# A change to a kernel

A Trainium2 kernel in raw Bass. Each change is traced through the code before it is run; then its result is given, and at the end why.

## The inputs

From the reference program:

~~~python
D_MODEL = 1024
BATCH = 1
SEQ = 512
DEPTH = 2
DA_HEADS = 8
DA_HEAD_DIM = 64
DA_WIDTH = DA_HEADS * 2 * DA_HEAD_DIM
SSD_WIDTH = D_MODEL
SSD_HEAD_DIM = 64
SSD_HEADS = SSD_WIDTH // SSD_HEAD_DIM
SSD_GROUPS = 2
SSD_STATE = 128
SSD_CONV = 4
SSD_CHUNK = 128
SSD_CONV_DIM = SSD_WIDTH + 2 * SSD_GROUPS * SSD_STATE
SW_HEADS = 16
SW_KV_HEADS = 2
SW_GQ = SW_HEADS // SW_KV_HEADS
SW_HEAD_DIM = 64
SW_WIDTH = SW_HEADS * SW_HEAD_DIM
SW_KV_WIDTH = SW_KV_HEADS * SW_HEAD_DIM
WINDOW = 128
Q_BLOCK = 128
EPS = 1e-5
N_EVEN = (DEPTH + 1) // 2
N_ODD = DEPTH // 2
EVEN_IN = 4 * DA_WIDTH + SSD_WIDTH + SSD_CONV_DIM + SSD_HEADS
EVEN_SPLITS = [DA_WIDTH, 2 * DA_WIDTH, 3 * DA_WIDTH, 4 * DA_WIDTH,
               4 * DA_WIDTH + SSD_WIDTH, 4 * DA_WIDTH + SSD_WIDTH + SSD_CONV_DIM]
ODD_IN = 2 * SW_WIDTH + 2 * SW_KV_WIDTH
ODD_SPLITS = [SW_WIDTH, SW_WIDTH + SW_KV_WIDTH, SW_WIDTH + 2 * SW_KV_WIDTH]
DEPTH_2 = 1
HEAD_DIM = 64
SB_HEADS = 4
DSA_HEADS = 4
NSA_HEADS = 4
def setup_inputs(seed=0):
    out = dict(first_inputs(seed))
    for name, value in second_inputs(seed + 1).items():
        if name != "x":
            out[name + "_2"] = value
    return out
def setup_inputs(seed=0):
    import zlib
    import numpy as np
    out = dict(_drawn_inputs(seed))
    spreads = {}
    factors = {'conv_b_a': 2.788,
     'ssd_norm_a': 3.955,
     'lambda_q1_a': 8.0,
     'lambda_k1_a': 8.0,
     'lambda_k2_a': 2.8,
     'subln_a': 6.812,
     'norm_c': 7.126,
     'b_in_c': 4.336,
     'cmp_pos_k_2': 8.0,
     'cmp_pos_v_2': 3.475,
     'norm_mem_q_2': 8.0,
     'norm_mem_kv_2': 6.816,
     'sinks_c': 4.913,
     'norm_ffn_2': 8.0}
    for name, (base, spread) in spreads.items():
        noise = np.random.default_rng([zlib.crc32(name.encode()), seed]).standard_normal(out[name].shape)
        drawn = base * np.exp(spread * noise) if base else spread * noise
        out[name] = __import__('jax').numpy.asarray(drawn.astype(out[name].dtype))
    for name, factor in factors.items():
        out[name] = (out[name] * factor).astype(out[name].dtype)
    return out
~~~

## The kernel

This version passes the check below. Parts that the changes do not touch are left out, as marked.

~~~python
import math
from contextlib import ExitStack
import concourse.bass as bass
import numpy as np
from concourse import mybir
F32 = mybir.dt.float32
F32R = mybir.dt.float32r
ALU = mybir.AluOpType
ACT = mybir.ActivationFunctionType
AXX = mybir.AxisListType.X
P = 128
D = 1024
S = 512
NT = S // P
KD = D // P
# ... lines 16 to 23 left out
NFF = FF // P
N_CMP = 31
EPS_A = 1e-5
# ... lines 27 to 40 left out
for _n, _w in [("norm_a", 8), ("norm_c", 8), ("norm_mix", 8), ("norm_mem_q", 8), ("norm_mem_kv", 8),
# ... lines 42 to 47 left out
_at = 0
for _n, _w in [("dt_bias", 16), ("a_log", 16), ("d_skip", 16), ("sinks", 16), ("lq1", 64), ("lk1", 64),
               ("lq2", 64), ("lk2", 64), ("bv", 128)]:
# ... lines 51 to 57 stand in the diff
_at = 0
for _n, _c in STAGES:
    START[_n] = _at
    _at += _c
N_UNITS = _at
def build(nc, w_dram, x_dram, mem_dram, const_dram, cols_dram, rows_dram, big_dram, out_dram):
    ctx = ExitStack()
    with ctx:
# ... lines 66 to 78 left out
        LINE = 512
# ... lines 80 to 85 left out
        ARENA = take(26624, LINE)
        arena = at("arena", [P, 26624], F32, ARENA)
        raw = sb("raw", [P, RAW, UNIT], LINE)
        x = sb("x", [P, NT, D], LINE)
        scr = sb("scr", [P, 4096], LINE)
        big_row = sb("big_row", [P, D], LINE)
# ... lines 92 to 95 left out
        ps = ctx.enter_context(nc.psum_tensor("ps", [P, 8, 512], F32))
# ... lines 97 to 116 left out
        def part(a, shape):
            n = 1
            for d in shape:
                n *= d
            v = arena[:, a:a + n]
            if len(shape) == 2:
                return v.rearrange("p (a b) -> p a b", a=shape[0])
            return v
# ... lines 125 to 139 left out
        def stream(sp, n_cut):
            end = min(cut_before[0] + n_cut + RAW, N_UNITS)
            for u in range(issued[0], end):
                if u >= RAW:
                    sp.wait_ge(lo_ready, u - RAW + 1)
                sp.dma_start(raw[:, u % RAW, :], w_dram[u]).then_inc(raw_loaded[u % RAW], 16)
            issued[0] = max(issued[0], end)
        first_unit = [0]
        def cut_high(act, u):
# ... lines 149 to 151 left out
            act.activation(cut_hi[:, u % CUT, :], raw[:, u % RAW, :], ACT.Copy).then_inc(hi_ready, 1)
        def cut_low(eng, u):
            eng.wait_ge(hi_ready, u + 1)
            eng.tensor_tensor(cut_lo[:, u % CUT, :], raw[:, u % RAW, :], cut_hi[:, u % CUT, :].bitcast(F32),
                              ALU.subtract).then_inc(lo_ready, 1)
# ... lines 157 to 163 left out
        def run(*parts):
            n_cut = sum(p.cuts for p in parts)
            with nc.Block() as block:
                @block.sync
                def _(sp):
                    for s in old_sems:
                        sp.sem_clear(s)
# ... lines 171 to 201 left out
        class Part:
            cuts = 0
            def sync(self, sp):
                pass
            def store(self, sp):
                pass
            def pe(self, pe):
                pass
            def act(self, act):
                pass
            def dve(self, dve):
                pass
# ... lines 214 to 217 left out
        const_loaded, x_loaded, small_loaded, big_loaded = (
            sem("const_loaded"), lasting_sem("x_loaded"), sem("small_loaded"), lasting_sem("big_loaded"))
# ... lines 220 to 223 left out
        class Setup(Part):
            def sync(self, sp):
                for t in range(NT):
                    sp.dma_start(x[:, t, :], x_dram[t * P:(t + 1) * P, :]).then_inc(x_tile[t], 16)
            def act(self, act):
                act.dma_start(consts[:, 0:P], const_dram[:, 0:P]).then_inc(const_loaded, 16)
                act.dma_start(cols[:, :], cols_dram).then_inc(small_loaded, 16)
                act.dma_start(rows[:, :], rows_dram.partition_broadcast(P)).then_inc(small_loaded, 16)
            def pe(self, pe):
                pe.wait_ge(const_loaded, 16)
            def dve(self, dve):
                dve.memset(neg_half, -0.5).then_inc(setup_chain, 1)
            def pool(self, pool):
                pool.wait_ge(setup_chain, 1)
        class Lambda(Part):
            def act(self, act):
                act.wait_ge(lam_dots, 2)
                act.activation(small[:, 334:336], small[:, 332:334], ACT.Exp).then_inc(lam_exps, 1)
                act.activation(small[:, 336:352], row("a_log"), ACT.Exp).then_inc(lam_exps, 1)
                act.wait_ge(tables_loaded, 16)
            def dve(self, dve):
                dve.wait_ge(small_loaded, 32)
                dve.tensor_tensor(scr[:, 0:64], row("lq1"), row("lk1"), ALU.mult).then_inc(setup_chain, 1)
                dve.tensor_tensor(scr[:, 64:128], row("lq2"), row("lk2"), ALU.mult).then_inc(setup_chain, 1)
                dve.wait_ge(setup_chain, 3)
                dve.tensor_reduce(small[:, 332:333], scr[:, 0:64], AXX, ALU.add).then_inc(lam_dots, 1)
                dve.tensor_reduce(small[:, 333:334], scr[:, 64:128], AXX, ALU.add).then_inc(lam_dots, 1)
# ... lines 251 to 259 left out
        class Norm(Part):
# ... lines 261 to 269 left out
            def act(self, act):
# ... lines 271 to 282 left out
                for k in range(KD):
                    act.wait_ge(self.turned, k + 1)
                    act.activation(h_hi[:, k, 0:self.n_tok], ps[:, k, 0:self.n_tok], ACT.Copy,
                                   scale=col(self.gain, k)).then_inc(self.out_hi, 1)
# ... lines 287 to 298 left out
            def dve(self, dve):
# ... lines 300 to 311 left out
                for k in range(KD):
                    dve.wait_ge(self.out_hi, k + 1)
                    dve.scalar_tensor_tensor(h_lo[:, k, 0:self.n_tok], ps[:, k, 0:self.n_tok], col(self.gain, k),
                                             h_hi[:, k, 0:self.n_tok].bitcast(F32), ALU.mult, ALU.subtract)\
                       .then_inc(self.out_lo, 1)
# ... lines 317 to 321 left out
            def pe(self, pe):
                if self.after:
                    pe.wait_ge(*self.after.banks_read())
                for t in range(self.nt):
                    pe.wait_ge(self.scaled, t + 1)
                    for k in range(KD):
                        last = pe.transpose(ps[:, k, t * P:(t + 1) * P], self.xs[:, t, k * P:(k + 1) * P], ident)
                        if t == self.nt - 1:
                            last.then_inc(self.turned, 1)
        class Projection(Part):
            def __init__(self, tag, stage, jobs, outs, nt=NT, banks=(0, 1, 2, 3, 4, 5, 6, 7), norm=None, low="dve", beside=None):
                self.done, self.out_act, self.out_dve = sem(tag + "_done"), sem(tag + "_out_act"), sem(tag + "_out_dve")
# ... lines 334 to 351 left out
            def emptied(self, pe, i):
                j = i - len(self.banks)
                if j >= 0:
                    who = self.outs[j][0]
                    n = sum(o[0] == who for o in self.outs[:j + 1])
                    pe.wait_ge(self.out_act if who == "act" else self.out_dve, n)
            def pe(self, pe):
                u, i, n_tok = self.u0, 0, self.nt * P
                for job in self.jobs:
                    if job[0] == "F":
                        self.emptied(pe, i)
                        w = unit(pe, u)
                        for k in range(KD):
                            if self.norm and i == 0:
                                pe.wait_ge(self.norm.out_lo, k + 1)
# ... lines 367 to 395 left out
            def act(self, act):
                for f in range(self.n + 1):
                    if f < self.n:
                        cut_high(act, self.u0 + f + 1)
                    for i, (who, what, dst, arg) in enumerate(self.outs):
# ... lines 401 to 404 left out
                        if what == "copy":
                            act.activation(dst, bank, ACT.Copy, scale=arg).then_inc(self.out_act, 1)
                        elif what == "silu":
                            act.activation(dst, bank, ACT.Silu).then_inc(self.out_act, 1)
                        elif what == "tanh":
                            act.activation(dst, bank, ACT.Tanh, scale=arg).then_inc(self.out_act, 1)
# ... lines 411 to 445 left out
        class Combine(Part):
# ... lines 447 to 453 left out
            def act(self, act):
                for k in range(1, self.nk):
                    cut_high(act, self.u0 + k)
            def pe(self, pe):
# ... lines 458 to 461 left out
                for k, b in order:
                    t, half = b // 2, b % 2
# ... lines 464 to 475 left out
            def dve(self, dve):
                for k in range(1, self.nk):
                    cut_low(dve, self.u0 + k)
                if self.x_back:
                    dve.wait_ge(x_loaded, self.x_back)
                for t in range(NT):
                    for half in range(2):
                        b = 2 * t + half
                        xv = x[:, t, half * 512:(half + 1) * 512]
                        dve.wait_ge(self.done, b + 1)
                        dve.tensor_tensor(xv, ps[:, b, :], xv, ALU.add).then_inc(self.out_dve, 1)
                        if self.after:
                            self.after.beside(dve, t, half)
# ... lines 489 to 492 left out
        class Turn(Part):
# ... lines 494 to 498 left out
            def pe(self, pe):
                for k in range(self.nk):
                    for t in range(NT):
                        last = pe.transpose(ps[:, k, t * P:(t + 1) * P], self.src(t, k), ident)
                    last.then_inc(self.turned, 1)
            def silus(self, act):
                self.silus_issued = True
                for k in range(self.nk):
                    act.activation(self.gate(k), self.gate(k), ACT.Silu).then_inc(self.silued, 1)
            def act(self, act):
                if self.gate and not self.silus_issued:
                    self.silus(act)
                for k in range(self.nk):
                    if self.gate:
                        act.wait_ge(self.gated, k + 1)
                        act.activation(self.dst(k)[0], self.gate(k), ACT.Copy).then_inc(self.out_hi, 1)
                    else:
                        act.wait_ge(self.turned, k + 1)
                        act.activation(self.dst(k)[0], ps[:, k, :], ACT.Copy, scale=self.gain(k))\
                           .then_inc(self.out_hi, 1)
            def dve(self, dve):
                for k in range(self.nk):
                    if self.gate:
                        dve.wait_ge(self.turned, k + 1)
                        dve.wait_ge(self.silued, k + 1)
                        dve.scalar_tensor_tensor(self.gate(k), ps[:, k, :], self.gain(k), self.gate(k),
                                                 ALU.mult, ALU.mult).then_inc(self.gated, 1)
                    else:
                        dve.wait_ge(self.out_hi, k + 1)
                        dve.scalar_tensor_tensor(self.dst(k)[1], ps[:, k, :], self.gain(k),
                                                 self.dst(k)[0].bitcast(F32), ALU.mult, ALU.subtract)\
                           .then_inc(self.out_lo, 1)
            def pool(self, pool):
                for k in range(self.nk if self.gate else 0):
                    pool.wait_ge(self.out_hi, k + 1)
                    pool.tensor_tensor(self.dst(k)[1], self.gate(k), self.dst(k)[0].bitcast(F32),
                                       ALU.subtract).then_inc(self.out_lo, 1)
            def banks_read(self):
                return (self.gated, self.nk) if self.gate else (self.out_lo, self.nk)
        def attend(tag, units, maps=1, fill=None, squares=None, lead=None):
# ... lines 539 to 549 left out
            def pe_turns(step):
                return first_turn(step + 1) - first_turn(step) if fill else 0
# ... lines 552 to 557 left out
            scored, maxed, expd, mixed, turned, pT_out, valued, out_done, dve_chain, esunk, squared = (
                sem(tag + "_" + m) for m in names)
# ... lines 560 to 571 left out
            with nc.Block() as block:
# ... lines 573 to 584 left out
                def _(pe):
# ... lines 586 to 588 left out
                    for step in range(n + LAG):
# ... lines 590 to 598 left out
                        if 2 <= step < n + 2:
# ... lines 600 to 606 left out
                            last.then_inc(turned, 1)
# ... lines 608 to 620 left out
                def _(act):
# ... lines 622 to 624 left out
                    for step in range(n + (LAG + 2 if squares else 2)):
# ... lines 626 to 639 left out
                        if 2 <= step < n + 2:
                            i, u = step - 2, units[step - 2]
                            nb = len(u["v"])
                            act.wait_ge(turned, i + 1)
# ... lines 644 to 657 left out
                def _(dve):
# ... lines 659 to 669 left out
                    for step in range(n + LAG + 1):
# ... lines 671 to 687 left out
                        if step < n:
                            i, u = step, units[step]
                            dve.wait_ge(scored, i + 1)
                            if i >= NP:
                                dve.wait_ge(turned, i - NP + 1)
# ... lines 693 to 719 left out
        def attend_pairs(tag, units, width, fill=None, lead=None):
# ... lines 721 to 731 left out
            def pe_turns(step, half):
                k = first_turn(step + 1) - first_turn(step) if fill else 0
                return (k + 1) // 2 if half == 0 else k // 2
            names = ["scored", "maxed", "expd", "turned", "pT_out", "valued", "out", "chain", "esink"]
            scored, maxed, expd, turned, pT_out, valued, out_done, dve_chain, esunk = (
                sem(tag + "_" + m) for m in names)
# ... lines 738 to 750 left out
            with nc.Block() as block:
# ... lines 752 to 763 left out
                def _(pe):
# ... lines 765 to 767 left out
                    for step in range(n + LAG):
# ... lines 769 to 775 left out
                        for g, heads_g in enumerate(groups):
# ... lines 777 to 789 left out
                            if 2 <= step < n + 2:
# ... lines 791 to 798 left out
                                last.then_inc(turned, 1)
# ... lines 800 to 805 left out
                def _(act):
# ... lines 807 to 809 left out
                    for step in range(n + 2):
                        for _ in range(turns(step)):
                            next(filler, None)
                        for g, heads_g in enumerate(groups):
                            if 2 <= step:
                                i, u = step - 2, units[step - 2]
                                w = u["w"]
                                act.wait_ge(turned, ng * i + g + 1)
# ... lines 818 to 842 left out
                def _(dve):
# ... lines 844 to 848 left out
                    if lead:
                        next(beside)
# ... lines 851 to 854 left out
                    for step in range(n + LAG + 1):
                        if step > LAG:
# ... lines 857 to 865 left out
                            if u.get("add"):
                                for m in range(2):
                                    half = u["out"][:, m * 64:m * 64 + 64]
                                    last = dve.scalar_tensor_tensor(half, ps[:, 5, m * 64:m * 64 + 64],
                                                                    stat(RDEN, i, m), half, ALU.mult, ALU.add)
# ... lines 871 to 875 left out
                        if step < n:
                            i, u = step, units[step]
                            dve.wait_ge(scored, i + 1)
                            if i >= NP:
                                dve.wait_ge(turned, ng * (i - NP) + ng)
# ... lines 881 to 890 left out
                        for _ in range(turns(step)):
                            next(filler, None)
                        for _ in range(beside_turns(step)):
                            next(beside, None)
# ... lines 895 to 902 left out
        Q, K, V, G, Z, XBC = 0, 4096, 8192, 12288, 16384, 20480
        qT, kT, gT = part(Q, [8, S]), part(K, [8, S]), part(G, [8, S])
        v_tok, z_tok = part(V, [NT, D]), part(Z, [NT, D])
        xbc = part(XBC, [12, S])
        dt_T = small[:, 400:912]
        jobs = [("F",)] * 16 + [("T", 512, 2)] * 4 + [("F",)]
        outs = [("act" if j % 2 == 0 else "dve", "copy", qT[:, j, :], 0.125 * 2.0 ** (j + 1)) for j in range(8)]
        outs += [("act" if j % 2 == 0 else "dve", "copy", kT[:, j, :], 1.0) for j in range(8)]
        for tok, what in ((v_tok, "copy"), (z_tok, "silu")):
            for c in range(2):
                for t in range(NT):
                    who = "act" if what == "silu" or t % 2 == 0 else "dve"
                    outs.append((who, what, tok[:, t, c * 512:(c + 1) * 512], 1.0))
        outs += [("dve", "copy", dt_T[:, :], 1.0)]
        norm_a = Norm("norm_a", x, NT, EPS_A, "norm_a", part(G, [NT, D]), lambda t: (x_tile[t], 16), first=0, tables=True)
        run(Setup(), norm_a, Projection("in_a", "in_a", jobs, outs, norm=norm_a), Lambda())
# ... lines 919 to 926 stand in the diff
                w = (t + 1) * P
                units.append(dict(q=[token(qT[m * 64:m * 64 + 64, h, :], t) for m in range(2)],
# ... lines 929 to 932 left out
        attend("da", units, maps=2, fill=fill_a, squares=lambda i: ss[:, i % NT * 8 + i // NT:i % NT * 8 + i // NT + 1])
# ... lines 934 to 936 left out
        sl_mean, sl_rooted, sl_scaled, silu_done = (
            sem(m) for m in ("sl_mean", "sl_rooted", "sl_scaled", "silu_done"))
# ... lines 939 to 956 stand in the diff
                pool.wait_ge(sl_mean, 1)
# ... lines 958 to 963 stand in the diff
                eng.tensor_tensor(ya_t, ya_t, rs[:, t * 8:t * 8 + 8].unsqueeze(2).broadcast_to([P, 8, P]),
                                  ALU.mult).then_inc(sl_scaled, 1)
# ... lines 966 to 983 left out
        gate_a = gT
        turn_a = Turn("ya", lambda t, k: y_a[:, t, k * P:(k + 1) * P], lambda k: (h_hi[:, k, :], h_lo[:, k, :]), 8,
                      lambda k: subln8, lambda k: gate_a[:, k, :])
# ... lines 987 to 1008 stand in the diff
                              xs_tok[:, t, :].rearrange("p (h d) -> p h d", h=SSD_H),
                              dtv[:, t * 16:(t + 1) * 16].unsqueeze(2).broadcast_to([P, SSD_H, SSD_P]),
# ... lines 1011 to 1017 left out
        turned_x, xs_out_act, xs_out_dve, decay_sums, decays_ready, cb_done, cb_masked, xdt_ready = (
            sem(m) for m in ("turned_x", "xs_out_act", "xs_out_dve", "decay_sums", "decays_ready", "cb_done",
                             "cb_masked", "xdt_ready"))
        def xs_dst(i):
# ... lines 1022 to 1036 stand in the diff
                        else:
# ... lines 1038 to 1044 stand in the diff
                for i in range(8):
                    c, g = i // 2, i % 2
# ... lines 1047 to 1063 stand in the diff
                                      ps[:, 6 + i, :].rearrange("p (i l) -> p i l", i=4),
                                      const("tri_le").unsqueeze(1).broadcast_to([P, 4, P]), ALU.mult)\
                       .then_inc(cb_masked, 1)
                dve.wait_ge(xs_out_act, 4)
                dve.wait_ge(xs_out_dve, 4)
                for t in range(NT - 1):
                    times_dt(dve, t, xdt_ready)
            def pool(self, pool):
# ... lines 1072 to 1080 stand in the diff
                             "st_done", "st_out", "y_out", "ssd_chain"))
        def per_head(a):
            return a.unsqueeze(2).broadcast_to([P, 8, SSD_P])
        def heads(a):
            return a.rearrange("p (h d) -> p h d", h=8)
# ... lines 1086 to 1113 stand in the diff
                        pe.wait_ge(st_out, i - 1)
                        pe.matmul(ps[:, 5, :], xbc[:, 10 + g, c * P:(c + 1) * P], state[:, g, :],
                                  start=True, stop=True)
# ... lines 1117 to 1121 left out
                    if i >= 2:
                        pe.wait_ge(y_out, i - 1)
                    for j in range(8):
                        h = g * 8 + j
# ... lines 1126 to 1131 stand in the diff
                    pe.matmul(ps[:, 6, :], b_tok[:, c, g * P:(g + 1) * P], xdd[i % 2], start=True, stop=True)\
                      .then_inc(st_done, 1)
            def act(self, act):
                for i in range(8):
                    for half in range(2):
                        act.wait_ge(segs_done, 2 * i + half + 1)
# ... lines 1138 to 1154 stand in the diff
                    if 1 <= i < 7:
                        pool.wait_ge(segs_done, 2 * i)
                        make_dstr(pool, i + 1)
                    if i >= 2:
                        pool.wait_ge(st_done, i - 1)
                    pool.tensor_tensor(heads(xdd[i % 2]), heads(xdt[:, c, g * 512:(g + 1) * 512]),
                                       per_head(decays[:, 64 + hs.start:64 + hs.stop]), ALU.mult)\
                        .then_inc(xdd_ready, 1)
                    pool.tensor_tensor(heads(y_b[:, c, g * 512:(g + 1) * 512]),
# ... lines 1164 to 1169 stand in the diff
                    links[0] += 1
                    ins.then_inc(ssd_chain, 1)
                    dve.wait_ge(ssd_chain, links[0])
                def mix(i):
                    dve.wait_ge(segs_exp, 2 * i + 2)
                    dve.tensor_tensor(exps[i % 2], exps[i % 2], cbm[:, i:i + 1, :].broadcast_to([P, 8, P]), ALU.mult)\
                       .then_inc(mixed_s, 1)
                dve.wait_ge(decays_ready, 1)
                dve.wait_ge(cb_masked, 2)
                mix(0)
                for i in range(8):
# ... lines 1181 to 1184 left out
                    y = y_b[:, c, g * 512:(g + 1) * 512]
                    tmp = arena[:, TMP:TMP + 512]
                    if c > 0:
                        dve.wait_ge(y_done, i + 1)
# ... lines 1189 to 1194 left out
                    dve.wait_ge(y_done, i + 1)
                    dve.tensor_tensor(y, ps[:, 4 + 3 * (i % 2), :], y, ALU.add).then_inc(y_out, 1)
                    if c > 0:
# ... lines 1198 to 1200 left out
                        dve.tensor_tensor(state[:, g, :], ps[:, 6, :], state[:, g, :], ALU.add).then_inc(st_out, 1)
                    else:
                        dve.wait_ge(st_done, i + 1)
                        dve.tensor_copy(state[:, g, :], ps[:, 6, :]).then_inc(st_out, 1)
                    dve.wait_ge(y_out, i + 1)
                    dve.tensor_tensor(y, y, z_tok[:, c, g * 512:(g + 1) * 512], ALU.mult).then_inc(z_scaled, 1)
# ... lines 1207 to 1223 stand in the diff
                       .then_inc(gs_scaled, 1)
            def act(self, act):
                act.wait_ge(gs_rooted, 1)
                for i in range(5, 8):
                    act.activation(groups_b[:, i, :], groups_b[:, i, :], ACT.Copy, scale=rs[:, i:i + 1])\
                       .then_inc(gs_scaled_act, 1)
# ... lines 1230 to 1237 stand in the diff
        out_a = Combine("out_a", "out_a", lambda k: (h_hi[:, k, :], h_lo[:, k, :]) if k < 8
                        else (yb[0][:, k - 8, :], yb[1][:, k - 8, :]), 16, x_back=16, before=turn_b)
        norm_c = Norm("norm_c", x, NT, EPS_A, "norm_c", part(12288, [NT, D]), out_a.ready,
                      first=START["in_c"], after=out_a)
        qT, kT, v_tok = part(0, [8, S]), part(4096, [2, S]), part(5120, [NT, P])
        gT, o_tok = part(5632, [8, S]), part(9728, [NT, D])
        jobs = [("F",)] * 10 + [("T", 128, 8)]
# ... lines 1245 to 1251 stand in the diff
                            banks=(6, 7), low="pool")
        units = []
# ... lines 1254 to 1268 left out
        turn_c = Turn("oc", lambda t, k: o_tok[:, t, k * P:(k + 1) * P], lambda k: (h_hi[:, k, :], h_lo[:, k, :]), 8,
                      gate=lambda k: gT[:, k, :])
        out_c = Combine("out_c", "out_c", lambda k: (h_hi[:, k, :], h_lo[:, k, :]), 8, before=turn_c)
        class RowNorm(Part):
            def __init__(self, tag, eps, after, loads, store=False):
                self.squared, self.mean, self.rooted, self.scaled = (
                    sem(tag + m) for m in ("_squared", "_mean", "_rooted", "_scaled"))
                self.eps, self.storing, self.before, self.loads = eps, store, after, loads
                after.after = self
            def act(self, act):
                for t in range(NT):
                    act.wait_ge(*self.before.ready(t))
                    act.activation(scr[:, t * D:(t + 1) * D], x[:, t, :], ACT.Square, scale=D ** -0.5,
                                   accum_out=ss[:, 32 + t:33 + t])\
                       .then_inc(self.squared, 1)
# ... lines 1284 to 1288 left out
            def scale(self, dve, t):
                dve.wait_ge(self.rooted, t + 1)
                dve.scalar_tensor_tensor(x[:, t, :], x[:, t, :], rs[:, 32 + t:33 + t], big_row[:, :],
# ... lines 1292 to 1296 left out
            def beside(self, dve, t, half):
                if t == 0:
                    dve.wait_ge(big_loaded, self.loads)
                elif half == 0:
# ... lines 1301 to 1303 left out
            def dve(self, dve):
                self.add_eps(dve, NT - 1)
                self.scale(dve, NT - 1)
            def store(self, sp):
                if self.storing:
                    for t in range(NT):
                        sp.wait_ge(self.scaled, t + 1)
                        sp.dma_start(out_dram[t * P:(t + 1) * P, :], x[:, t, :]).then_inc(stored, 16)
                    sp.wait_ge(stored, 16 * NT)
        class TwoNorms(Norm):
# ... lines 1314 to 1318 left out
            def weigh(self, eng, t):
                eng.wait_ge(*self.ready(t))
                eng.tensor_tensor(self.xs[:, t, :], x[:, t, :], big_row[:, :], ALU.mult).then_inc(self.weighted, 1)
            def act(self, act):
                for t in range(NT):
                    act.wait_ge(*self.ready(t))
                    act.activation(scr[:, t * D:(t + 1) * D], x[:, t, :], ACT.Square, scale=D ** -0.5,
# ... lines 1326 to 1329 left out
                    act.activation(scr[:, t * D:(t + 1) * D], self.xs[:, t, :], ACT.Square, scale=D ** -0.5,
# ... lines 1331 to 1333 left out
                for k in range(KD):
                    act.wait_ge(self.turned, k + 1)
                    act.activation(h_hi[:, k, :], ps[:, k, :], ACT.Copy, scale=col(self.gain, k))\
                       .then_inc(self.out_hi, 1)
# ... lines 1338 to 1355 left out
            def beside(self, dve, t, half):
                if t == 0 and half == 0:
                    dve.wait_ge(big_loaded, 16)
# ... lines 1359 to 1364 left out
            def dve(self, dve):
                self.mix(dve, NT - 1)
                self.scale(dve, NT - 1)
                cut_low(dve, self.first)
                for k in range(KD):
                    dve.wait_ge(self.out_hi, k + 1)
                    dve.scalar_tensor_tensor(h_lo[:, k, :], ps[:, k, :], col(self.gain, k),
                                             h_hi[:, k, :].bitcast(F32), ALU.mult, ALU.subtract)\
                       .then_inc(self.out_lo, 1)
# ... lines 1374 to 1388 left out
        outs = []
# ... lines 1390 to 1411 left out
        with nc.Block() as block:
# ... lines 1413 to 1473 left out
            def _(act):
                filler = fill_m2.act(act)
                def log_term(h):
# ... lines 1477 to 1479 left out
                    for b in range(NT):
                        act.wait_ge(sb_nabs, 4 * h + b + 1)
                        act.activation(nab[:, b, b * P:S], nab[:, b, b * P:S], ACT.Exp, scale=-1.0).then_inc(sb_exp, 1)
# ... lines 1483 to 1488 left out
                for h in range(4):
# ... lines 1490 to 1492 left out
                    for b in range(NT):
# ... lines 1494 to 1496 left out
                        act.activation(sb_p[:, b, b * P:S], z_bank(3, b), ACT.Exp).then_inc(sb_w, 1)
# ... lines 1498 to 1573 left out
        class Selection:
            turns = 3 * P // 8 + 3
            def sync(self, sp):
                sp.dma_start(mem_x, mem_dram.rearrange("(t p) d -> p t d", p=P)).then_inc(mem_loaded, 16)
                sp.dma_start(big_row[:, :], big_dram[1, :].partition_broadcast(P)).then_inc(big_loaded, 16)
# ... lines 1579 to 1597 left out
            def act(self, act, filler):
                next(filler)
                for i in range(12):
                    t, h = 1 + i // 4, i % 4
                    act.wait_ge(ix_scored, i + 1)
                    if i == 11:
                        act.wait_ge(ix_sum, 4)
                    act.activation(relu_of(t, h), ps[:, i % 6, 0:(t + 1) * P], ACT.Relu).then_inc(ix_relu, 1)
                for t in range(NT):
                    act.activation(tv[:, t, 452:464], tv[:, t, 452:464], ACT.Tanh, scale=0.5).then_inc(gates_done, 1)
                for j in range(10):
                    act.activation(gm[:, j, :], gm[:, j, :], ACT.Tanh, scale=0.5).then_inc(gate_m2, 1)
# ... lines 1610 to 1654 left out
        class Compression(Part):
            n = cuts = 4
            pe_turns, starts = 32, range(0, 32, 8)
            u0 = START["cmp"]
# ... lines 1659 to 1680 left out
            def act(self, act):
                act.activation(block_hi[:, :, :], blocks, ACT.Copy).then_inc(cm_hi, 1)
                for q in range(1, 5):
                    cut_high(act, self.u0 + q)
                    yield
                act.wait_ge(cm_hid, 1)
                for j in range(2):
                    act.activation(gelued[:, j * P:(j + 1) * P], ps[0:32, 6 + j, 0:P], ACT.Gelu_apprx_tanh)\
                       .then_inc(cm_gelu, 1)
# ... lines 1690 to 1694 left out
            def dve(self, dve):
                for _ in range(4):
                    yield
                dve.wait_ge(cm_turned, 2)
                dve.tensor_copy(hid_k, ps[:, 6, P:P + 32]).then_inc(cm_hidden, 1)
                dve.tensor_copy(hid_v4.rearrange("p (h n) -> p h n", h=4),
                                ps[:, 7, P:P + 32].unsqueeze(1).broadcast_to([P, 4, 32])).then_inc(cm_hidden, 1)
                dve.wait_ge(cm_two, 1)
                dve.tensor_copy(kc_T, ps[:, 6, 0:32]).then_inc(cm_out, 1)
                dve.wait_ge(cm_diag, 1)
                for h in range(4):
                    rows_h = slice(32 * h, 32 * h + 32)
                    dve.tensor_copy(vc_diag[rows_h, h * 64:(h + 1) * 64], ps[rows_h, 7, 0:64]).then_inc(cm_out, 1)
# ... lines 1708 to 1814 left out
        class Up(Part):
            cuts, nk = 6, 8
            u0 = START["up"]
            out_lo = merged_lo
            def banks_read(self):
                return up_gated, 24
            def pe(self, pe):
                pe.wait_ge(turn_o.out_lo, 6)
                for i in range(24):
                    half, br, j = i // 12, i // 4 % 3, i % 4
# ... lines 1825 to 1835 left out
            def act(self, act):
                for f in range(1, 6):
                    cut_high(act, self.u0 + f)
                    if f == 4:
                        for j in range(4):
                            act.wait_ge(up_added, 5 + j)
                            act.activation(h_hi[:, j, :], m_sum[:, j, :], ACT.Copy, scale=0.5).then_inc(merged_hi, 1)
                cut_high(act, self.u0 + 6)
                for j in range(4, 8):
                    act.wait_ge(up_last, j - 3)
                    act.activation(h_hi[:, j, :], m_sum[:, j, :], ACT.Copy, scale=0.5).then_inc(merged_hi, 1)
            def dve(self, dve):
                for i in range(24):
                    half, br, j = i // 12, i // 4 % 3, i % 4
# ... lines 1850 to 1866 left out
            def low(self, dve, j):
# ... lines 1868 to 1870 left out
            def pool(self, pool):
                added = 0
                for i in range(20):
                    half, br, j = i // 12, i // 4 % 3, i % 4
# ... lines 1875 to 1908 left out
        class FeedForward(Part):
            done, silu, prod, hi, lo = (sem(m) for m in ("ff_done", "ff_silu", "ff_prod", "ff_hi", "ff_lo"))
            cuts = 2 * NFF
            u0 = START["ffn_in"]
# ... lines 1913 to 1925 left out
            def act(self, act):
                for j in range(NFF + 1):
                    if j < NFF:
                        cut_high(act, self.u0 + 2 * j + 1)
                        act.wait_ge(self.done, 2 * j + 1)
                        if j >= 3:
                            act.wait_ge(self.prod, j - 2)
                        act.activation(silu_of[:, j % 3, :], ps[:, 2 * j % 8, :], ACT.Silu).then_inc(self.silu, 1)
                        cut_high(act, self.u0 + 2 * j + 2)
                    if j:
                        act.wait_ge(self.prod, j)
                        act.activation(ff[0][:, j - 1, :], prod_of[:, (j - 1) % 3, :], ACT.Copy).then_inc(self.hi, 1)
# ... lines 1938 to 2042 left out
    for half in range(2):
# ... lines 2044 to 2081 left out
~~~

## The check

Each version is built for the chip and then run in the instruction-level simulator with its race detector on. The run must end, and the outputs must be finite and agree with the reference within bounds. A version can fail by a data race, a semaphore race, a deadlock, NaN or inf, wrong values, a read of memory that it has not written, or a refusal by the build. The simulator fills memory that was never written with NaN and refuses most reads of bytes that still belong to an earlier tile.

## Change 1, to the kernel above

~~~diff
--- before.py
+++ after.py
@@ -51,7 +51,7 @@
     ROWS[_n] = (_at, _w)
     _at += _w
 N_ROWS = _at
-STAGES = [("in_a", 33), ("in_a2", 20), ("out_a", 16), ("in_c", 11), ("in_c2", 8), ("out_c", 8), ("in_m", 19),
+STAGES = [("in_a", 33), ("in_a2", 12), ("in_a3", 8), ("out_a", 16), ("in_c", 11), ("in_c2", 8), ("out_c", 8), ("in_m", 19),
           ("in_m2", 10), ("in_m3", 14), ("cmp", 4), ("mem_kv", 4), ("up", 6),
           ("out_m", 8), ("mem_q", 2), ("mem_out", 2), ("ffn_in", 2 * NFF), ("ffn_out", NFF)]
 START = {}
@@ -919,8 +919,9 @@
         y_a = x
         conv_chain = sem("conv_chain")
         outs = [("dve", "conv", xbc[:, j, :], (4 * j, j, conv_chain)) for j in range(12)]
-        outs += [("act", "copy", gT[:, j, :], 1.0) for j in range(8)]
-        fill_a = Projection("in_a2", "in_a2", [("F",)] * 20, outs, banks=(6, 7), low="pool")
+        fill_a = Projection("in_a2", "in_a2", [("F",)] * 12, outs, banks=(6, 7), low="pool")
+        fill_g = Projection("in_a3", "in_a3", [("F",)] * 8, [("act", "copy", gT[:, j, :], 1.0) for j in range(8)],
+                            banks=(2, 3), low="pool")
         units = []
         for h in range(DA_H):
             for t in range(NT):
@@ -939,18 +940,33 @@
         dt_turned, dt_chain, dt_biased, dt_exp, dt_ln, dta_ready = (
             sem(m) for m in ("dt_turned", "dt_chain", "dt_biased", "dt_exp", "dt_ln", "dta_ready"))
         heads_a = y_a[:, :, :].rearrange("p t (g w) -> p (t g) w", w=P)
+        class GateFill(Part):
+            cuts = fill_g.n
+            def pe_turns(self, pe, k):
+                self.on_pe = self.on_pe if self.started_pe else fill_g.pe(pe)
+                self.started_pe = True
+                for _ in range(k):
+                    next(self.on_pe)
+            def act_turn(self, act):
+                self.on_act = self.on_act if self.started_act else fill_g.act(act)
+                self.started_act = True
+                next(self.on_act)
+            started_pe = started_act = False
+        gates = GateFill()
         class DtAndScale(Part):
             def pe(self, pe):
                 for t in range(NT):
                     last = pe.transpose(ps[:, 7, t * 16:(t + 1) * 16], dt_T[0:16, t * P:(t + 1) * P],
                                         ident[0:16, 0:16])
                 last.then_inc(dt_turned, 1)
+                gates.pe_turns(pe, 8)
             def act(self, act):
                 nabs = small[:, 784:848]
                 act.wait_ge(dt_biased, 1)
                 act.activation(nabs, nabs, ACT.Exp).then_inc(dt_exp, 1)
                 act.wait_ge(dt_exp, 1)
                 act.activation(nabs, nabs, ACT.Ln, bias=1.0).then_inc(dt_ln, 1)
+                gates.act_turn(act)
                 for j in range(12):
                     act.activation(xbc[:, j, :], xbc[:, j, :], ACT.Silu).then_inc(silu_done, 1)
             def pool(self, pool):
@@ -958,6 +974,7 @@
                 for t in range(NT):
                     pool.tensor_tensor(rs[:, t * 8:t * 8 + 8], ms[:, t * 8:t * 8 + 8], neg_half[:, 0:8], ALU.pow)\
                         .then_inc(sl_rooted, 1)
+                cut_low(pool, fill_g.u0 + 1)
             def scale(self, eng, t):
                 eng.wait_ge(sl_rooted, t + 1)
                 ya_t = heads_a[:, t * 8:t * 8 + 8, :]
@@ -987,22 +1004,27 @@
         class TurnWaits(Part):
             def pe(self, pe):
                 pe.wait_ge(sl_scaled, NT)
-                pe.wait_ge(xs_out_act, 5)
-                pe.wait_ge(xs_out_dve, 5)
-                pe.wait_ge(decays_ready, 1)
-                pe.wait_ge(cb_masked, 2)
+                pe.wait_ge(y_out, 8)
+                pe.wait_ge(st_out, 8)
+                pe.wait_ge(segs_exp, 16)
+                pe.wait_ge(fill_g.out_act, 8)
+        class TurnRead(Part):
+            def pe(self, pe):
+                pe.wait_ge(turn_a.gated, 8)
+        class TurnDone(Part):
+            def pe(self, pe):
+                pe.wait_ge(turn_a.out_lo, 8)
         xs_tok, xdt = part(0, [NT, D]), part(4096, [NT, D])
         TMP = 8192
-        x_place = x[:, :, :].rearrange("p t d -> p (t d)")
         def two(v, n):
             return [v[:, 0:n], v[:, n:2 * n]]
         xdd = two(arena[:, 8704:9728], 512)
         dstr = [v.rearrange("p (h l) -> p h l", h=8) for v in (arena[:, 10752:11776], big_row[:, :])]
-        exps = [v.rearrange("p (h l) -> p h l", h=8) for v in two(x_place[:, 2048:4096], 1024)]
+        exps = [v.rearrange("p (h l) -> p h l", h=8) for v in (scr[:, 3072:4096], arena[:, 9728:10752])]
         b_tok = scr[:, 0:1024].rearrange("p (c n) -> p c n", c=NT)
         cbm = scr[:, 1024:2048].rearrange("p (i l) -> p i l", i=8)
         state = scr[:, 2048:3072].rearrange("p (g d) -> p g d", g=2)
-        y_b = part(G, [NT, D])
+        y_b = part(XBC, [NT, D])
         xdt_pool = sem("xdt_pool")
         def times_dt(eng, t, done):
             eng.tensor_tensor(xdt[:, t, :].rearrange("p (h d) -> p h d", h=SSD_H),
@@ -1022,15 +1044,16 @@
             if i < 8:
                 return xs_tok[:, i // 2, (i % 2) * 512:(i % 2 + 1) * 512]
             return scr[:, (i - 8) * 512:(i - 7) * 512]
+        turn_banks = (0, 1, 4, 5)
         class TokenMajor(Part):
             def pe(self, pe):
                 pe.wait_ge(dt_chain, 1)
                 for i in range(10):
                     t, half = (i // 2, i % 2) if i < 8 else (2 * (i - 8), 2)
-                    b = i % 5
+                    b = turn_banks[i % 4]
                     pe.wait_ge(silu_done, 4 * half + 4)
-                    if i >= 5:
-                        pe.wait_ge(xs_out_act if (i - 5) % 2 == 0 else xs_out_dve, (i - 5) // 2 + 1)
+                    if i >= 4:
+                        pe.wait_ge(xs_out_act if i % 2 == 0 else xs_out_dve, (i - 4) // 2 + 1)
                     for j in range(4):
                         if half < 2:
                             src = xbc[:, half * 4 + j, t * P:(t + 1) * P]
@@ -1038,7 +1061,9 @@
                             src = xbc[:, 8 + j % 2, (t + j // 2) * P:(t + j // 2 + 1) * P]
                         last = pe.transpose(ps[:, b, j * P:(j + 1) * P], src, ident)
                     last.then_inc(turned_x, 1)
+                    gates.pe_turns(pe, 1)
                 pe.wait_ge(dta_ready, 1)
+                pe.wait_ge(xs_out_dve, 5)
                 for j, name in enumerate(("tri_le", "tri_gt", "ones")):
                     last = pe.matmul(ps[:, 5, j * 64:(j + 1) * 64], const(name), dta, start=True, stop=True)
                 last.then_inc(decay_sums, 1)
@@ -1047,17 +1072,19 @@
                     last = pe.matmul(ps[:, 6 + i // 4, (i % 4) * P:(i % 4 + 1) * P], xbc[:, 8 + g, c * P:(c + 1) * P],
                                      xbc[:, 10 + g, c * P:(c + 1) * P], start=True, stop=True)
                 last.then_inc(cb_done, 1)
+                gates.pe_turns(pe, 6)
             def act(self, act):
+                gates.act_turn(act)
                 for i in range(0, 10, 2):
                     act.wait_ge(turned_x, i + 1)
-                    act.activation(xs_dst(i), ps[:, i % 5, :], ACT.Copy).then_inc(xs_out_act, 1)
-                turn_a.silus(act)
+                    act.activation(xs_dst(i), ps[:, turn_banks[i % 4], :], ACT.Copy).then_inc(xs_out_act, 1)
+                gates.act_turn(act)
                 act.wait_ge(decay_sums, 1)
                 act.activation(decays, ps[:, 5, 0:192], ACT.Exp).then_inc(decays_ready, 1)
             def dve(self, dve):
                 for i in range(1, 10, 2):
                     dve.wait_ge(turned_x, i + 1)
-                    dve.tensor_copy(xs_dst(i), ps[:, i % 5, :]).then_inc(xs_out_dve, 1)
+                    dve.tensor_copy(xs_dst(i), ps[:, turn_banks[i % 4], :]).then_inc(xs_out_dve, 1)
                 dve.wait_ge(cb_done, 1)
                 for i in range(2):
                     dve.tensor_tensor(cbm[:, 4 * i:4 * i + 4, :],
@@ -1072,9 +1099,11 @@
                 pool.wait_ge(dta_ready, 1)
                 make_dstr(pool, 0)
                 make_dstr(pool, 1)
+                cut_low(pool, fill_g.u0 + 2)
                 pool.wait_ge(xs_out_act, 4)
                 pool.wait_ge(xs_out_dve, 4)
                 times_dt(pool, NT - 1, xdt_pool)
+                cut_low(pool, fill_g.u0 + 3)
         off_read, z_scaled, sd_squared = sem("off_read"), sem("z_scaled"), sem("sd_squared")
         xdd_ready, skip_ready, segs_done, segs_exp, mixed_s, y_done, st_done, st_out, y_out, ssd_chain = (
             sem(m) for m in ("xdd_ready", "skip_ready", "segs_done", "segs_exp", "mixed_s", "y_done",
@@ -1086,28 +1115,30 @@
         def squares_of(act, i):
             c, g = i // 2, i % 2
             act.wait_ge(z_scaled, i + 1)
-            if i >= 2:
-                act.wait_ge(sd_squared, i - 1)
-            act.activation(arena[:, 9728 + (i % 2) * 512:10240 + (i % 2) * 512],
+            act.wait_ge(st_out, i + 1)
+            act.activation(xdt[:, c, g * 512:(g + 1) * 512],
                            y_b[:, c, g * 512:(g + 1) * 512], ACT.Square, accum_out=ss[:, i:i + 1])\
                .then_inc(sd_squared, 1)
         class Chunks(Part):
             def pe(self, pe):
                 def segs(i):
                     pe.wait_ge(dstr_ready, i + 1)
-                    if i >= 2:
-                        pe.wait_ge(segs_exp, 2 * i - 2)
+                    if i >= 1:
+                        pe.wait_ge(segs_exp, 2 * i)
                     for j in range(8):
-                        last = pe.matmul(ps[:, 2 * (i % 2) + j // 4, (j % 4) * P:(j % 4 + 1) * P],
+                        last = pe.matmul(ps[:, j // 4, (j % 4) * P:(j % 4 + 1) * P],
                                          dstr[i % 2][:, j, :], const("tri_le"), start=True, stop=True)
                         if j % 4 == 3:
                             last.then_inc(segs_done, 1)
-                pe.wait_ge(turn_a.gated, 8)
+                pe.wait_ge(xs_out_act, 5)
+                pe.wait_ge(decays_ready, 1)
+                pe.wait_ge(cb_masked, 2)
                 segs(0)
                 for i in range(8):
                     c, g = i // 2, i % 2
                     if i < 7:
                         segs(i + 1)
+                    gates.pe_turns(pe, 3 if i < 7 else 0)
                     if c > 0:
                         if c > 1 or g:
                             pe.wait_ge(off_read, i - 2)
@@ -1126,6 +1157,7 @@
                         last = pe.matmul(ps[:, 4 + 3 * (i % 2), j * 64:(j + 1) * 64], exps[i % 2][:, j, :],
                                          xdt[:, c, h * 64:(h + 1) * 64], start=True, stop=True)
                     last.then_inc(y_done, 1)
+                    gates.pe_turns(pe, 3 if i < 6 else 1 if i == 6 else 0)
                     pe.wait_ge(xdd_ready, i + 1)
                     if i:
                         pe.wait_ge(st_out, i)
@@ -1138,17 +1170,19 @@
                         if i >= 2 and half == 0:
                             act.wait_ge(y_done, i - 1)
                         act.activation(exps[i % 2][:, 4 * half:4 * half + 4, :],
-                                       ps[:, 2 * (i % 2) + half, :].rearrange("p (i l) -> p i l", i=4), ACT.Exp)\
+                                       ps[:, half, :].rearrange("p (i l) -> p i l", i=4), ACT.Exp)\
                            .then_inc(segs_exp, 1)
+                    if i in (0, 1, 3, 4, 5, 7):
+                        gates.act_turn(act)
                     if i >= 2:
                         squares_of(act, i - 2)
+                turn_a.silus(act)
                 squares_of(act, 6)
                 squares_of(act, 7)
             def pool(self, pool):
                 pool.wait_ge(decays_ready, 1)
                 pool.wait_ge(xdt_ready, 3)
-                pool.wait_ge(turn_a.out_lo, 8)
-                pool.wait_ge(turn_a.out_hi, 8)
+                pool.wait_ge(turned_x, 10)
                 for i in range(8):
                     c, g = i // 2, i % 2
                     hs = slice(c * 16 + g * 8, c * 16 + g * 8 + 8)
@@ -1164,6 +1198,8 @@
                                        heads(xs_tok[:, c, g * 512:(g + 1) * 512]),
                                        per_head(row("d_skip")[:, g * 8:(g + 1) * 8]), ALU.mult)\
                         .then_inc(skip_ready, 1)
+                    if i in (0, 1, 3, 4, 5):
+                        cut_low(pool, fill_g.u0 + 4 + (0, 1, 3, 4, 5).index(i))
             def dve(self, dve):
                 links = [0]
                 def link(ins):
@@ -1207,17 +1243,21 @@
         gs_mean, gs_rooted, gs_scaled, gs_scaled_act = (
             sem(m) for m in ("gs_mean", "gs_rooted", "gs_scaled", "gs_scaled_act"))
         groups_b = y_b[:, :, :].rearrange("p t (g w) -> p (t g) w", w=512)
-        class GroupScale(Part):
-            def sync(self, sp):
-                sp.wait_ge(y_done, 8)
-                sp.dma_start(x[:, :, :], x_dram.rearrange("(t p) d -> p t d", p=P)).then_inc(x_loaded, 16)
-                sp.dma_start(big_row[:, :], big_dram[0, :].partition_broadcast(P)).then_inc(big_loaded, 16)
+        class GroupMean(Part):
             def pool(self, pool):
                 pool.wait_ge(gs_mean, 1)
                 pool.tensor_tensor(rs[:, 0:8], ms[:, 0:8], neg_half[:, 0:8], ALU.pow).then_inc(gs_rooted, 1)
             def dve(self, dve):
                 dve.wait_ge(sd_squared, 8)
                 dve.tensor_scalar(ms[:, 0:8], ss[:, 0:8], 1.0 / 512, EPS_A, ALU.mult, ALU.add).then_inc(gs_mean, 1)
+        class GroupScale(Part):
+            def sync(self, sp):
+                sp.wait_ge(y_done, 8)
+                sp.dma_start(big_row[:, :], big_dram[0, :].partition_broadcast(P)).then_inc(big_loaded, 16)
+            def store(self, sp):
+                sp.wait_ge(turn_a.turned, 8)
+                sp.dma_start(x[:, :, :], x_dram.rearrange("(t p) d -> p t d", p=P)).then_inc(x_loaded, 16)
+            def dve(self, dve):
                 dve.wait_ge(gs_rooted, 1)
                 for i in range(5):
                     dve.tensor_scalar(groups_b[:, i, :], groups_b[:, i, :], rs[:, i:i + 1], None, ALU.mult)\
@@ -1230,8 +1270,6 @@
             def pe(self, pe):
                 pe.wait_ge(gs_scaled, 5)
                 pe.wait_ge(gs_scaled_act, 3)
-                pe.wait_ge(y_out, 8)
-                pe.wait_ge(st_out, 8)
         yb = halves("yb", ARENA, ARENA + 4096, 8)
         turn_b = Turn("yb", lambda t, k: y_b[:, t, k * P:(k + 1) * P], lambda k: (yb[0][:, k, :], yb[1][:, k, :]), 8,
                       lambda k: col("ssd_norm", k))
@@ -1245,7 +1283,8 @@
         outs = [("dve", "bias", qT[:, j, :], (col("bq", j), const("sw_q")[:, j:j + 1])) for j in range(8)]
         outs += [("dve", "bias", kT[:, j, :], (col("bk", j), 1.0)) for j in range(2)]
         outs += [("dve", "add_row", v_tok[:, t, :], row("bv")) for t in range(NT)]
-        run(DtAndScale(), TokenMajor(), TurnWaits(), turn_a, Chunks(), GroupScale(), turn_b, out_a, norm_c,
+        run(gates, DtAndScale(), TokenMajor(), Chunks(), TurnWaits(), GroupMean(), turn_a, TurnRead(), GroupScale(), turn_b,
+            TurnDone(), out_a, norm_c,
             Projection("in_c", "in_c", jobs, outs, norm=norm_c))
         fill_c = Projection("in_c2", "in_c2", [("F",)] * 8,
                             [("dve", "bias", gT[:, j, :], (col("bg", j), 1.0)) for j in range(8)],
~~~

### Trace

1. The hunks, in order.
- STAGES: `in_a2` 20 becomes 12, new `in_a3` 8. The total stays 20.
- `fill_a` keeps 12 conv jobs. New `fill_g` has 8 F jobs into gT, banks 2 and 3, cut_low on pool.
- `GateFill` hands out PE and ACT turns. DtAndScale gets 8 PE turns, one ACT turn and cut_low +1.
- TurnWaits now waits y_out, st_out, segs_exp and fill_g.out_act. TurnRead and TurnDone are added.
- exps move to scr[3072:4096] and arena[9728:10752]; y_b moves from G to XBC.
- TokenMajor: banks 0,1,4,5, 10+6 PE turns, 2 ACT turns, cut_low +2 and +3. `turn_a.silus` leaves it.
- squares_of writes into xdt. Chunks: segs in banks 0,1, gate turns, silus after the i loop, cut_low +4 to +8.
- GroupMean is split off. The x load goes to `store`, after `turn_a.turned`. `run` is reordered, turn_a after Chunks.

2. Do the generator turns add up? PE: 8 + 10 + 6 + 7*3 + 6*3 + 1 = 64 = 8 jobs of 8 k. ACT: 1 + 1 + 1 + 6 = 9, which is `range(self.n + 1)` with n = 8. cut_low: 1 + 2 + 5 = 8, against `cuts = fill_g.n`. The yields are in left-out lines, but the totals match.

3. TokenMajor banks. i=4 reuses bank 0 and waits xs_out_act 1, the copy of i=0. i=5 waits xs_out_dve 1 (i=1). i=9 reuses bank 1 from i=5 and waits xs_out_dve 5//2+1 = 3, the third DVE copy, i=5. Bank 5 last holds i=7, read by DVE copy 4; `pe.wait_ge(xs_out_dve, 5)` covers the decay sums.

4. Chunks banks. segs(0) takes banks 0,1, last holding i=8 and i=9. xs_out_act 5 is waited here, and xs_out_dve 5 was waited before the decay sums. segs(i) waits segs_exp 2i, both exps of i-1. Bank 4 for y is freed by ACT copy 4, bank 7 by cb_masked 2, bank 5 by decays_ready. Banks 2,3 belong to the gates alone; turn_a reuses them only after `pe.wait_ge(fill_g.out_act, 8)`.

5. Can PE and ACT lock each other? Unit 2 starts at PE turn 16, in TokenMajor i=8; ACT turn 1 precedes the xs copies and pool cuts +2 after two make_dstr. Middle: unit 5 starts at turn 40 in Chunks i=2, needing the cut by ACT turn 4 (after exps i=1) and pool's cut after i=1. segs(i+1) needs exps that ACT issues before that step's gate turn. No cycle among these.

6. Memory of y_b. XBC plus 4096 floats covers xbc rows 0 to 7, still read by the transposes. Pool's first skip write follows `pool.wait_ge(turned_x, 10)`. Rows 8 to 11 (B and C) lie above 24576 and stay intact. gT is at 12288 to 16384, no longer shared with y_b.

7. exps and squares. arena 9728 to 10752 sits between xdd (ends 9728) and dstr[0] (starts 10752). scr 3072 on is past state. Squares overwrite an xdt slice: z_scaled i+1 follows y_done i+1, and st_out i+1 follows the st matmul, which waited xdd_ready i+1. Both readers have finished.

8. The sp queue. GroupScale.sync waits y_done 8, yet gate units must be streamed before that; the store must be reached before out_a needs x. How `run` orders sync, stream and store is left out (171 to 201). One stream call after all syncs, or stores after all streaming, would block; the printed lines do not show it. This remains a risk only.

9. The silus. gT used to be written in the attend block, an earlier Block than its Silu. Now ACT writes it inside this run: `act.activation(dst, bank, ACT.Copy, scale=arg).then_inc(self.out_act, 1)`. The later code is `turn_a.silus(act)`, whose body, printed whole, is `act.activation(self.gate(k), self.gate(k), ACT.Silu)` with no wait. Which increments of fill_g.out_act has ACT seen, directly or through others?
- PE's `emptied` waits out_act n-1 for job n with two banks: job 7 (turn 56, i=5) waits out_act 6. That covers gT 0 to 5.
- ACT then waits z_scaled and st_out up to 6 in squares_of(5), which follow PE's i=5. So gT 0 to 5 are ordered.
- Outputs 6 and 7 come from the last ACT turns, after i=5 and i=7. Job 7 is finished only by PE turn 63, so its output is written in the turn after i=7.
- The wait for out_act 8 stands in TurnWaits.pe, which no ACT instruction before the silus depends on.

10. Does queue order on ACT close it? The issue queue is FIFO, but completion is another matter. The Trainium skill, in "VectorE: DVE Perf Modes", reports stale same-engine read-after-write without a semaphore, including a ScalarE accumulator output used as the next op's scale. The kernel itself adds such waits: `act.wait_ge(dt_exp, 1)` between Exp and Ln on nabs, and the old squares_of waited `sd_squared, i - 1` for scratch that only ACT wrote. Between the gT[7] copy and its Silu stand a Square and seven Silus, but no wait that covers the copy. In-place Silu both reads and rewrites those bytes, so the pair is unordered.

11. Could turn_a cover it later? DVE waits silued and turned, and PE waits out_act 8, but these order gating after both writes, not the Silu after the copy. Nothing closes step 9.

12. The x reload waits turn_a.turned 8, after every read of y_a by the transposes. TurnRead holds turn_b's banks until gated 8, TurnDone holds out_a until out_lo 8, and big_row's load waits y_done 8, past all dstr[1] reads. These hold.

13. Weighing: banks, arena spans and turn counts hold. The ACT copy into gT[:,6] and gT[:,7] followed by Silu with no wait on fill_g.out_act is present on every schedule. The hidden sp ordering could give a hang instead, but no printed line proves it. The forecast is a data race on gT reported by the detector.

Verdict before the run: it fails with a data race (chance of passing: 21 in 100).

### Result

The version deadlocked.

~~~text
DeadlockException: Deadlock detected!
simulate(): machine quiescent with 18 timeline(s) still parked — deadlock:
  core 0 I-2949: parked on SemWait { wait: SyncWait { sync_type: semaphore, id: 181, ant_name: Some("y_done"), wait_mode: sem_ge_imm, wait_value: Some(8), wait_reg: None }, receive_overhead_ns: 0 }
  core 0 I-3229: parked on SemWait { wait: SyncWait { sync_type: semaphore, id: 164, ant_name: Some("dstr_ready"), wait_mode: sem_ge_imm, wait_value: Some(3), wait_reg: None }, receive_overhead_ns: 12 }
  core 0 I-4433: parked on SemWait { wait: SyncWait { sync_type: semaphore, id: 101, ant_name: Some("raw_loaded1"), wait_mode: sem_ge_imm, wait_value: Some(272), wait_reg: None }, receive_overhead_ns: 4 }
  core 0 I-4710: parked on SemWait { wait: SyncWait { sync_type: semaphore, id: 179, ant_name: Some("segs_exp"), wait_mode: sem_ge_imm, wait_value: Some(4), wait_reg: None }, receive_overhead_ns: 7 }
  core 0 I-5031: parked on SemWait { wait: SyncWait { sync_type: semaphore, id: 103, ant_name: Some("hi_ready"), wait_mode: sem_ge_imm, wait_value: Some(50), wait_reg: None }, receive_overhead_ns: 35 }
[cut]
~~~

## Trying a fix

Step 8's risk is real: SP's `y_done` 8 wait holds unit 49, so ACT's `raw_loaded1` 272 and pool's `hi_ready` 50 starve. Stream gate units first; issue x before the remaining stream, likely ahead of `store`. Step 9's silus also need `fill_g.out_act` 8. The message is cut.

~~~diff
--- before.py
+++ after.py
@@ -1177,4 +1177,5 @@
                     if i >= 2:
                         squares_of(act, i - 2)
+                act.wait_ge(fill_g.out_act, 8)
                 turn_a.silus(act)
                 squares_of(act, 6)
@@ -1253,7 +1254,7 @@
         class GroupScale(Part):
             def sync(self, sp):
+                stream(sp, gates.cuts)
                 sp.wait_ge(y_done, 8)
                 sp.dma_start(big_row[:, :], big_dram[0, :].partition_broadcast(P)).then_inc(big_loaded, 16)
-            def store(self, sp):
                 sp.wait_ge(turn_a.turned, 8)
                 sp.dma_start(x[:, :, :], x_dram.rearrange("(t p) d -> p t d", p=P)).then_inc(x_loaded, 16)
~~~

The early `stream` loads through unit 56 and needs only pool's eight gate cuts, all before `y_done` 8. Then `turn_a.turned` 8 needs no further unit, so x arrives before `out_a`, and the later stream resumes from `issued`. The new ACT wait counts copies already issued. Risks are the left-out body of `run`, the host's packing of `in_a3`, and a race that the deadlock hid. On the printed lines, passing is more likely than not. Chance of passing: 72 in 100.

The patched version passed the check.

The run confirms the freed order: `stream(sp, gates.cuts)`, then `y_done` 8, then `turn_a.turned` 8 and the x load. The patched version was not run on a chip. That it loads through unit 56, and that `store` comes too late, rest on left-out lines. The patch cures the hang and keeps the change's banks and gate turns; later units still wait for `turned` 8. The Silu hunk was not tested alone, so it is not proven.

## Why change 1 failed

The rule is plain semaphore arithmetic: an increment that depends on a later instruction of the waiting queue never comes. It follows from `sp.wait_ge(y_done, 8)` standing in `sync`, ahead of the loads that the gates need.

The old kernel had the same SP wait, but no unit had to be cut before the eighth `y_done`, so it was harmless.

A chip would hang too: the Trainium skill ("Debugging Trainium Hangs") lists unsatisfiable semaphore waits as a cause.

The trace in hindsight. Step 8 reached the place, asked the right question and left it as "This remains a risk only". The printed code all but decides it, if `run` makes one `stream` call with the sum `n_cut`; that call stands in left-out lines. In the passing kernel `stream` must wait `lo_ready` for nearly every cut of the run, those of `in_c` included. DVE makes the cuts of `in_c` after `dve.wait_ge(x_loaded, self.x_back)` in `out_a`, and the old `sync` issued that x load. Had the whole stream come first, the passing kernel would have hung, so the SP wait precedes the streaming.

Step 5 counted turns and cuts correctly but left SP out of the cycle. Step 12 took the x reload as reachable. In `store` it would likely hang on either side of the main stream (not run): before it by the gates, after it by `in_c`'s cuts. The patched version therefore streams the gate units first and issues the x load in `sync`.

The Silu hazard of steps 9 to 11 is well argued, but the message does not report it, and step 13 wrongly ranked it above the hang. The patched version does not have it: `act.wait_ge(fill_g.out_act, 8)` now stands before `turn_a.silus(act)`.

To carry over. When work that consumes streamed weights is moved ahead of an event, check every wait on that event in the queue that issues the stream. The unchanged waits of a passing kernel can reveal an issue order that is not printed.
